# A change to a kernel

A Trainium2 kernel in raw Bass. Each change is traced through the code before it is run; then its result is given, and at the end why.

## The inputs

From the reference program:

~~~python
D_MODEL = 1024
BATCH = 1
SEQ = 1024
DEPTH = 1
CHUNK = 64
HEAD_DIM = 64
NORM_EPS = 1e-6
SB_HEADS = 4
SB_BLOCK = 128
SWA_HEADS = 4
SWA_KV_HEADS = 2
SWA_GROUP = SWA_HEADS // SWA_KV_HEADS
SWA_WINDOW = 128
SWA_WINDOW_CHUNKS = SWA_WINDOW // CHUNK
GLA_HEADS = 4
GLA_DK = 64
GLA_DV = 128
GLA_GATE_RANK = 16
GLA_GATE_TAU = 16.0
SB_W = SB_HEADS * HEAD_DIM
SWA_QW = SWA_HEADS * HEAD_DIM
SWA_KVW = SWA_KV_HEADS * HEAD_DIM
GLA_KW = GLA_HEADS * GLA_DK
GLA_VW = GLA_HEADS * GLA_DV
MIX_W = SB_W + SWA_QW + GLA_VW
IN_SPLITS = (SB_W, SB_W, SB_W, SWA_QW, SWA_KVW, SWA_KVW, GLA_KW, GLA_KW, GLA_VW, GLA_VW, GLA_GATE_RANK)
IN_W = sum(IN_SPLITS)
PEER_HEADS = 8
PEER_KEYS = 128
PEER_EXPERTS = PEER_KEYS * PEER_KEYS
PEER_DQ = 256
PEER_TOPK = 16
PEER_TOKEN_BLOCK = 128
kernel_name = "hybrid_sb_swa_gla_peer_trunk"
F32 = jnp.float32
_drawn_inputs = setup_inputs
def setup_inputs(seed: int = 0) -> dict:
    key = jax.random.key(seed)
    ks = jax.random.split(key, 20)
    n = jax.random.normal
    L, D = DEPTH, D_MODEL
    return {
        "x": n(ks[0], (BATCH, SEQ, D), F32),
        "c": n(ks[1], (BATCH, D), F32),
        "w_ada": n(ks[2], (L, D, 6 * D), F32) * (0.3 * D ** -0.5),
        "b_ada": n(ks[3], (L, 6 * D), F32) * 0.01,
        "g_norm_mix": 1.0 + 0.02 * n(ks[4], (L, D), F32),
        "w_in": n(ks[5], (L, D, IN_W), F32) * D ** -0.5,
        "g_q": 1.0 + 0.02 * n(ks[6], (L, HEAD_DIM), F32),
        "g_k": 1.0 + 0.02 * n(ks[7], (L, HEAD_DIM), F32),
        "sinks": 0.5 * n(ks[8], (L, SWA_HEADS), F32),
        "w_gla_a": n(ks[9], (L, GLA_GATE_RANK, GLA_KW), F32) * GLA_GATE_RANK ** -0.5,
        "b_gla_a": 0.01 * n(ks[10], (L, GLA_KW), F32),
        "g_mix_out": 1.0 + 0.02 * n(ks[11], (L, MIX_W), F32),
        "w_out": n(ks[12], (L, MIX_W, D), F32) * MIX_W ** -0.5,
        "g_norm_ffn": 1.0 + 0.02 * n(ks[13], (L, D), F32),
        "w_peer_q": n(ks[14], (L, D, PEER_HEADS * PEER_DQ), F32) * D ** -0.5,
        "peer_keys": n(ks[15], (L, 2, PEER_KEYS, PEER_DQ // 2), F32) * (PEER_DQ // 2) ** -0.5,
        "peer_u": n(ks[16], (L, PEER_EXPERTS, D), F32) * D ** -0.5,
        "peer_v": n(ks[17], (L, PEER_EXPERTS, D), F32),
    }
def setup_inputs(seed=0):
    import zlib
    import numpy as np
    out = dict(_drawn_inputs(seed))
    spreads = {}
    factors = {'b_ada': 3.414,
     'g_norm_mix': 6.988,
     'g_q': 8.0,
     'g_k': 8.0,
     'sinks': 8.0,
     'w_gla_a': 3.623,
     'b_gla_a': 64.0,
     'g_mix_out': 21.594,
     'g_norm_ffn': 26.198}
    for name, (base, spread) in spreads.items():
        noise = np.random.default_rng([zlib.crc32(name.encode()), seed]).standard_normal(out[name].shape)
        drawn = base * np.exp(spread * noise) if base else spread * noise
        out[name] = __import__('jax').numpy.asarray(drawn.astype(out[name].dtype))
    for name, factor in factors.items():
        out[name] = (out[name] * factor).astype(out[name].dtype)
    return out
~~~

## The kernel

This version passes the check below. Parts that the changes do not touch are left out, as marked.

~~~python
from contextlib import ExitStack
import numpy as np
import concourse.bass as bass
from concourse import mybir
F32 = mybir.dt.float32
F32R = mybir.dt.float32r
U32 = mybir.dt.uint32
ALU = mybir.AluOpType
ACT = mybir.ActivationFunctionType
AX = mybir.AxisListType
P = 128
T = 1024
NT = T // P
D = 1024
KD = D // P
HALF = 512
EPS = 1e-6
HD = 64
H = 4
DV = 128
CHUNK = 64
# ... lines 22 to 24 left out
KEYS = 128
TOPK = 16
# ... lines 27 to 31 left out
TM_SBV, TM_SWQ, TM_SWK, TM_SWV, TM_GV, TM_GG = 0, 256, 512, 640, 768, 1280
QKG = 6
SWA_ORDER = (0, 2, 1, 3)
NA = 4
NB_TILES = NT - NA
TA = NA * P
TBD = NB_TILES * P
PICKS = P * NA
class Steps:
    def __init__(self, eng, sem):
        self.eng, self.sem, self.n = eng, sem, 0
# ... lines 43 to 56 left out
def allocators(nc, ctx):
    def sb(name, shape, dt=F32):
        return ctx.enter_context(nc.sbuf_tensor(name, shape, dt))
    def ps(name, shape, dt=F32):
        return ctx.enter_context(nc.psum_tensor(name, shape, dt))
    def sem(name):
        TAKEN.append(nc.alloc_semaphore(name))
        return TAKEN[-1]
    return sb, ps, sem
class Norm:
    def __init__(self, nc, ctx, k, src, which, hi, lo, tag):
        sb, ps, sem = allocators(nc, ctx)
        self.nc, self.k, self.src, self.which, self.hi, self.lo = nc, k, src, which, hi, lo
        self.x = sb(tag + "x", [P, 4, D])
        self.square = sb(tag + "square", [P, D])
        self.ssq = sb(tag + "ssq", [P, NT])
        self.std = sb(tag + "std", [P, NT])
        self.rstd = sb(tag + "rstd", [P, NT])
        self.eps = sb(tag + "eps", [P, 1])
        self.xn = sb(tag + "xn", [P, 2, D])
        self.full = sb(tag + "full", [P, 2, KD, P])
        self.turned = ps(tag + "turned", [P, 2, KD, P])
        self.x_in = [sem(tag + f"x_in{b}") for b in range(4)]
        (self.ssq_ready, self.std_ready, self.rstd_ready, self.normed, self.turned_ready, self.full_ready,
         self.hi_ready, self.lo_ready, self.eps_ready) = map(
            sem, [tag + n for n in ("ssq_ready", "std_ready", "rstd_ready", "normed", "turned_ready", "full_ready",
                                    "hi_ready", "lo_ready", "eps_ready")])
    def columns(self, parts, n):
        per = NT // len(parts)
        return parts[n // per][:, :, n % per * P:(n % per + 1) * P]
# ... lines 87 to 99 left out
    def split_high(self, act, n):
        act.wait_ge(self.full_ready, n + 1)
        self.nc.scalar.activation(self.columns(self.hi, n), self.full[:, n % 2], ACT.Copy).then_inc(self.hi_ready, 1)
# ... lines 103 to 122 left out
    def split_low(self, pool, n):
        pool.wait_ge(self.hi_ready, n + 1)
        self.nc.gpsimd.tensor_tensor(self.columns(self.lo, n), self.full[:, n % 2],
                                     self.columns(self.hi, n).bitcast(F32), ALU.subtract).then_inc(self.lo_ready, 1)
# ... lines 127 to 176 left out
        sb, ps, sem = allocators(nc, ctx)
# ... lines 178 to 290 left out
        sb, ps, sem = allocators(nc, ctx)
# ... lines 292 to 374 left out
def stick_breaking(nc, k, d, fm, tm, o, w_out):
    units = [(h, j) for h in range(H) for j in range(NT - 1, -1, -1)]
    REST = slice(H * HD, D)
    SQRT_AT = NT + 1
    SCALE_AT = SQRT_AT + 3
    assert SCALE_AT + 2 * NT <= len(units)
    DEPTH = 3
# ... lines 382 to 385 left out
        sb, ps, sem = allocators(nc, ctx)
        soft = sb("sb_soft", [P, DEPTH, T])
        sp_sb = sb("sb_p", [P, 2, T])
        run = sb("sb_run", [P, 2, T])
# ... lines 390 to 595 left out
        sb, ps, sem = allocators(nc, ctx)
# ... lines 597 to 736 left out
        sb, ps, sem = allocators(nc, ctx)
# ... lines 738 to 931 left out
    def __init__(self, d, raw, arrived):
        self.d, self.raw, self.arrived = d, raw, arrived
# ... lines 934 to 936 left out
def project_out(nc, k, d, o, w_out, x1):
    with ExitStack() as ctx:
        sb, ps, sem = allocators(nc, ctx)
        full = sb("po_full", [P, 2, KD, P])
        hi = sb("po_hi", [P, KD, T], F32R)
        lo = sb("po_lo", [P, KD, T], F32R)
# ... lines 943 to 950 left out
        stored = [sem("po_stored0"), sem("po_stored1")]
# ... lines 952 to 957 left out
        with nc.Block() as block:
# ... lines 959 to 975 left out
            def _(act):
                def split_w(s):
                    act.wait_ge(w_in, 16 * (s + 1))
                    nc.scalar.activation(whi[:, s], raw[:], ACT.Copy).then_inc(whi_ready, 1)
                split_w(0)
                for n in range(NT):
# ... lines 982 to 986 left out
                    nc.scalar.activation(full[:, n % 2], turned[:, n % 2], ACT.Copy).then_inc(full_ready, 1)
                    act.wait_ge(full_ready, n + 1)
                    nc.scalar.activation(hi[:, :, n * P:(n + 1) * P], full[:, n % 2], ACT.Copy).then_inc(hi_ready, 1)
            @block.vector
            def _(dve):
# ... lines 992 to 994 left out
                def residual(n):
                    s, t = units[n]
                    dve.wait_ge(y_ready, n + 1)
                    nc.vector.tensor_tensor(gated[:, n % 2], y[:, n % 2], k.gate1[:, s * HALF:(s + 1) * HALF],
                                            ALU.mult).then_inc(gated_ready, 1)
# ... lines 1000 to 1003 left out
                for n in range(NT):
                    dve.wait_ge(hi_ready, n + 1)
                    at = slice(n * P, (n + 1) * P)
# ... lines 1007 to 1016 left out
            def _(pe):
                def turn(n):
# ... lines 1019 to 1025 left out
                for n, (s, t) in enumerate(units):
# ... lines 1027 to 1032 left out
                    for kk in range(KD):
                        for a, b in ((hi, whi), (hi, wlo), (lo, whi)):
                            mm = nc.tensor.matmul(y[:, n % 2], a[:, kk, t * P:(t + 1) * P], b[:, s, kk],
                                                  start=kk == 0 and a is hi and b is whi, stop=kk == KD - 1 and a is lo)
                    mm.then_inc(y_ready, 1)
# ... lines 1038 to 1064 stand in the diff
        self.load(sp, 1, 1)
    def load_and_store(self, sp, n, c, more):
        if more:
# ... lines 1068 to 1079 stand in the diff
            act.wait_ge(self.dots_ready, n - 1)
        self.nc.scalar.activation(self.uhi[:, c], self.u[:, c], ACT.Copy).then_inc(self.uhi_ready, 1)
    def split_low(self, eng, n, c, first):
        eng.wait_ge(self.uhi_ready, n + 1)
        if not first:
            eng.wait_ge(self.dots_ready, n - 1)
        eng.tensor_tensor(self.ulo[:, c], self.u[:, c], self.uhi[:, c].bitcast(F32),
                          ALU.subtract).then_inc(self.ulo_ready, 1)
    def dots(self, pe, n, c, first):
# ... lines 1089 to 1108 stand in the diff
        self.d = d
        self.raw, self.keys, self.iota = sb("ro_raw", [P, 2, KD, P]), sb("ro_keys", [P, 2, KEYS]), sb("ro_iota", [P, TOPK])
        self.w_in, self.const_in = sem("ro_w_in"), sem("ro_const_in")
    def load(self, sp):
        sp.dma_start(self.raw[:], self.d["w_peer_q"][0]).then_inc(self.w_in, 16)
        sp.dma_start(self.keys[:], self.d["peer_keys_T"]).then_inc(self.const_in, 16)
        sp.dma_start(self.iota[:], self.d["iota_rep"][:, 0:TOPK]).then_inc(self.const_in, 16)
def route(nc, k, d, hi, lo, first_T, second_T, gate_T, sparse, acts, inputs):
    ROWS = 3
    SHORT = 4
    WIDE = ROWS * TOPK
    CAND = WIDE + (TOPK - ROWS) * SHORT
    assert all((a + 1) * (b + 1) > TOPK for a in range(ROWS, TOPK) for b in range(SHORT, TOPK))
    LOWEST = -3.0e38
# ... lines 1123 to 1129 stand in the diff
        wlo = sb("ro_wlo", [P, 2, KD, P], F32R)
        qT = sb("ro_qT", [P, 2, T])
        score = sb("ro_score", [P, 2, NT, KEYS])
        rest = sb("ro_rest", [P, NT, KEYS])
# ... lines 1134 to 1144 left out
        pick = sb("ro_pick", [P, NT, TOPK, TOPK])
# ... lines 1146 to 1150 left out
        hi_ready, lo_ready, q_ready, qT_ready, s_ready, score_ready, score_used, shifted_ready, \
            exp_ready, vec = map(sem, ("ro_hi_ready", "ro_lo_ready", "ro_q_ready", "ro_qT_ready",
# ... lines 1153 to 1155 left out
        token_ready, expert_ready = sem("ro_token_ready"), sem("ro_expert_ready")
        LINKS = 26
        with nc.Block() as block:
            @block.sync
            def _(sp):
                ahead.load_first(sp)
                def chunks(h):
                    for c in range(PER_HEAD):
                        ahead.load_and_store(sp, PER_HEAD * h + c, c % 2, True)
# ... lines 1165 to 1167 left out
                with sp.Fori(1, PH - 1) as h:
                    sp.wait_ge(lo_ready, 2 * h + 2)
                    sp.dma_start(raw[:], d["w_peer_q"][bass.ds(h + 1, 1)].rearrange("a p b k c -> (a p) b k c")).then_inc(w_in, 16)
                    chunks(h)
                chunks(PH - 1)
                for n in range(PH * PER_HEAD, ROUTED):
                    ahead.load_and_store(sp, n, n % 2, n < ROUTED - 2)
                ahead.stores_done(sp, ROUTED)
            @block.gpsimd
            def _(pool):
                def split(h, p):
                    pool.wait_ge(hi_ready, 2 * h + p + 1)
                    nc.gpsimd.tensor_tensor(wlo[:, p], raw[:, p], whi[:, p].bitcast(F32),
                                            ALU.subtract).then_inc(lo_ready, 1)
                def head(h, last):
                    for c in range(PER_HEAD):
# ... lines 1184 to 1190 stand in the diff
                with pool.Fori(1, PH - 1) as h:
                    head(h, False)
                head(PH - 1, True)
                for n in range(PH * PER_HEAD, ROUTED):
                    ahead.split_low(pool, n, n % 2, False)
            @block.tensor
            def _(pe):
                pe.wait_ge(const_in, 32)
                def queries(h, p, first):
# ... lines 1200 to 1202 left out
                    for s in range(2):
                        at = slice(s * HALF, (s + 1) * HALF)
# ... lines 1205 to 1218 left out
                def dots(h, pair, first):
                    for c in range(2):
                        ahead.dots(pe, PER_HEAD * h + 2 * pair + c, c, first and pair == 0)
# ... lines 1222 to 1238 left out
                for n, src in enumerate((first_key, second_key, gate)):
                    dst = (q_ps[:], s_ps[:].rearrange("p t c -> p (t c)"), q_ps[:])[n]
# ... lines 1241 to 1248 left out
            def _(act):
                def split(h, p):
                    act.wait_ge(w_in, 16 * h + 16)
                    nc.scalar.activation(whi[:, p], raw[:, p], ACT.Copy).then_inc(hi_ready, 1)
                def head(h, first, last):
# ... lines 1254 to 1263 left out
                    def chunks(pair):
                        for c in range(2):
                            n, turn = PER_HEAD * h + 2 * pair + c, PER_HEAD // 2 * h + pair
                            ahead.gelu(act, n, c, turn, first and pair == 0)
                            ahead.split_high(act, n + 2, c, turn + 1, False)
# ... lines 1269 to 1303 left out
            def _(dve):
                def gates(h, count, signal=None):
# ... lines 1306 to 1313 left out
                def head(h, first):
                    base = 0 if first else h * LINKS - 3
                    done = [0]
                    def link(ins):
                        done[0] += 1
                        ins.then_inc(vec, 1)
                        dve.wait_ge(vec, base + done[0])
                        dve.nop(nofuse=True)
                    def top16(values, at, source, left, end=None):
                        for i in range(2):
                            src = left if i else source
                            part = slice(8 * i, 8 * i + 8)
                            for t in range(NT):
                                last = nc.vector.max(values[:, t, part], src[:, t])
                            link(last)
                            for t in range(NT):
                                last = nc.vector.max_index(at[:, t, part], values[:, t, part], src[:, t])
                            if i == 0:
                                for t in range(NT):
                                    last = nc.vector.match_replace(left[:, t], values[:, t, part], src[:, t], LOWEST)
# ... lines 1334 to 1339 left out
                    if not first:
                        gates(h - 1, base + done[0])
                        done[0] += 3
                        dve.wait_ge(vec, base + done[0])
                    for part, a, z, wide in ((cand[:, :, 0:WIDE], 0, ROWS, TOPK), (cand[:, :, WIDE:], ROWS, TOPK, SHORT)):
                        last = nc.vector.tensor_tensor(part.rearrange("p t (a b) -> p t a b", b=wide),
# ... lines 1346 to 1361 left out
                    for p, dst in ((0, first_key), (1, second_key)):
# ... lines 1363 to 1365 left out
                        link(nc.vector.tensor_tensor(pick[:], pick[:],
                                                     top_key[:, p].unsqueeze(2).to_broadcast([P, NT, TOPK, TOPK]),
                                                     ALU.mult))
                        link(nc.vector.tensor_reduce(dst[:, :, bass.ds(h * TOPK, TOPK)], pick[:], AX.X, ALU.add))
                    assert done[0] == LINKS - (3 if first else 0), done
                dve.wait_ge(const_in, 32)
                head(0, True)
                with dve.Fori(1, PH) as h:
                    head(h, False)
                gates(PH - 1, PH * LINKS - 3, picked)
                nc.vector.scalar_tensor_tensor(expert[:], second_key[:, 0:NA], float(KEYS), first_key[:, 0:NA],
# ... lines 1377 to 1500 stand in the diff
    ST = CH // 2
    NY = 2 * NB_TILES
    HELD = NY // 2
    PER = PICKS // ST
    assert PER == RING
    with ExitStack() as ctx:
        sb, ps, sem = allocators(nc, ctx)
        u = sb("ex_u", [P, 2, KD, P])
        uhi = sb("ex_uhi", [P, 2, KD, P], F32R)
        ulo = sb("ex_ulo", [P, 2, KD, P], F32R)
        v = sb("ex_v", [P, 2, D])
        vhi = sb("ex_vhi", [P, 2, 2, D], F32R)
        vlo = sb("ex_vlo", [P, 2, 2, D], F32R)
        g = sb("ex_g", [P, 2, TBD])
        act_sb = sb("ex_act", [P, 2, TBD])
# ... lines 1516 to 1527 stand in the diff
            y_ready, y_added, held_ready, zeroed, pick_weighted, row_added = map(sem, (
                "ex_uhi_ready", "ex_ulo_ready", "ex_vhi_ready", "ex_vlo_ready", "ex_dots_ready",
# ... lines 1530 to 1544 stand in the diff
                stage(s, s % 2, False, True)
        with nc.Block() as block:
            @block.sync
            def _(sp):
                def load_u(n, c):
                    sp.dma_start(u[:, c], one(d["peer_u"], n, "a p k i -> (a p) k i")).then_inc(u_in[c], 16)
                def load_v(n, c):
                    sp.dma_start(v[:, c], one(d["peer_v"], n, "a i d -> (a i) d")).then_inc(v_in[c], 16)
                def load_g(n, c):
                    if isinstance(n, int):
                        src = scratch[:, :, n].rearrange("b i t -> i b t")
                    else:
                        src = scratch[:, :, bass.ds(n, 1)].rearrange("b i j t -> i b (j t)")
                    sp.dma_start(g[:, c].rearrange("p (b t) -> p b t", b=NB), src).then_inc(g_in[c], 16)
# ... lines 1559 to 1563 left out
                for c in range(2):
                    sp.wait_ge(ulo_ready, c + 1)
                    load_u(2 + c, c)
                def stage(s, b, first, last):
                    for c in range(2):
                        n = 2 * s + c
                        if not last:
                            sp.wait_ge(ulo_ready, n + 3)
                            load_u(n + 4, c)
                        if not last or n + 2 < CH:
                            sp.wait_ge(weighted, n + 1)
                            load_g(n + 2, c)
                            sp.wait_ge(vlo_ready, n + 1)
                            load_v(n + 2, c)
                run(sp, stage)
# ... lines 1579 to 1581 left out
                for t in range(NT):
                    sp.wait_ge(result_ready, t + 1)
                    sp.dma_start(result[t * P:(t + 1) * P, :], total[:, t]).then_inc(stored, 16)
                sp.wait_ge(stored, 16 * NT)
# ... lines 1586 to 1613 stand in the diff
                    pe.wait_ge(uhi_ready, n + 1)
                    if not first:
                        pe.wait_ge(gelu_ready, n - 1)
                    for kk in range(KD):
                        for b in (hi, lo):
                            nc.tensor.matmul(dots[:, c], uhi[:, c, kk], b[:, kk], start=kk == 0 and b is hi, stop=False)
                    pe.wait_ge(ulo_ready, n + 1)
                    for kk in range(KD):
                        mm = nc.tensor.matmul(dots[:, c], ulo[:, c, kk], hi[:, kk], start=False, stop=kk == KD - 1)
# ... lines 1623 to 1640 left out
                def stage(s, b, first, last):
                    for c in range(2):
                        dot_products(2 * s + c, c, first and b == 0)
                        if not first or b:
                            outputs(s - 1, 1 - b, c, first, False)
# ... lines 1646 to 1649 left out
            def _(act):
                def split_u(n, c, turn, first):
                    act.wait_ge(u_in[c], 16 * turn + 16)
                    if not first:
                        act.wait_ge(dots_ready, n - 1)
                    nc.scalar.activation(uhi[:, c], u[:, c], ACT.Copy).then_inc(uhi_ready, 1)
                for c in range(2):
                    split_u(c, c, 0, True)
                def stage(s, b, first, last):
                    for c in range(2):
                        n = 2 * s + c
                        act.wait_ge(v_in[c], 16 * s + 16)
                        if not first:
                            act.wait_ge(held_ready, HELD * s - HELD)
                        nc.scalar.activation(vhi[:, b, c], v[:, c], ACT.Copy).then_inc(vhi_ready, 1)
                        act.wait_ge(dots_ready, n + 1)
                        if not first or b:
                            act.wait_ge(wlo_ready, n - 1)
                        nc.scalar.activation(act_sb[:, c], dots[:, c], ACT.Gelu).then_inc(gelu_ready, 1)
                        if not last or n + 2 < CH:
                            split_u(n + 2, c, s + 1, False)
                        act.wait_ge(weighted, n + 1)
                        nc.scalar.activation(whi[:, b, c], act_sb[:, c], ACT.Copy).then_inc(whi_ready, 1)
                run(act, stage)
            @block.vector
            def _(dve):
                def low_u(n, c, first):
# ... lines 1677 to 1679 left out
                    nc.vector.tensor_tensor(ulo[:, c], u[:, c], uhi[:, c].bitcast(F32), ALU.subtract).then_inc(ulo_ready, 1)
                def add(s, n, first):
                    dst = total[:, NA + (HELD + n) // 2, n % 2 * HALF:(n % 2 + 1) * HALF]
                    dve.wait_ge(y_ready, HELD * s + n + 1)
                    if first:
                        nc.vector.tensor_copy(dst, y[:, n % 2]).then_inc(y_added, 1)
                    else:
                        nc.vector.tensor_tensor(dst, dst, y[:, n % 2], ALU.add).then_inc(y_added, 1)
# ... lines 1688 to 1691 left out
                def weigh(s, c):
                    dve.wait_ge(g_in[c], 16 * s + 16)
                    dve.wait_ge(gelu_ready, 2 * s + c + 1)
                    nc.vector.tensor_tensor(act_sb[:, c], act_sb[:, c], g[:, c], ALU.mult).then_inc(weighted, 1)
                def low_weights(s, b, c):
                    dve.wait_ge(whi_ready, 2 * s + c + 1)
# ... lines 1698 to 1711 stand in the diff
                        dve.wait_ge(row_added, PER * s + i - NA + 1)
# ... lines 1713 to 1718 stand in the diff
                    opening = first and b == 0
                    weigh_picks(s, b, s // 2)
                    for c in range(2):
                        n = 2 * s + c
                        add_row(s, 4 * c, opening)
                        if not first:
                            dve.wait_ge(held_ready, HELD * s - HELD)
                        low_v(s, b, c)
                        add_row(s, 4 * c + 1, opening)
                        weigh(s, c)
                        if not last or n + 2 < CH:
                            low_u(n + 2, c, False)
                        low_weights(s, b, c)
                        if not opening:
                            add(s - 1, 2 * c, first)
                        add_row(s, 4 * c + 2, opening)
# ... lines 1735 to 1741 stand in the diff
                            at = slice(half * HALF, (half + 1) * HALF)
                            last = nc.vector.tensor_tensor(total[:, t, at], held[:, 2 * (t - NA) + half],
                                                           k.gate2[:, at], ALU.mult)
                    else:
                        last = nc.vector.tensor_tensor(total[:, t], total[:, t], k.gate2[:], ALU.mult)
                    last.then_inc(gated, 1)
# ... lines 1748 to 1750 left out
                dve.wait_ge(y_added, HELD * (ST - 1))
                dve.wait_ge(row_added, PICKS)
                for t in range(NT):
                    if t < HELD:
                        add(ST - 1, t, False)
                    if t == NA:
                        dve.wait_ge(held_ready, HELD * ST)
                        dve.wait_ge(y_added, HELD * ST)
# ... lines 1759 to 1761 left out
class Sparse:
    def __init__(self, nc, ctx):
        sb = allocators(nc, ctx)[0]
        self.token = sb("sp_token", [P, NA])
# ... lines 1766 to 1776 stand in the diff
        k.ident = sb("ident", [P, P])
        k.shift, k.scale = sb("shift", [P, 2, KD]), sb("scale", [P, 2, KD])
        k.gate2 = sb("gate2", [P, D])
        with ExitStack() as mix:
# ... lines 1781 to 1785 left out
            with ExitStack() as parts:
                with ExitStack() as normed:
                    hi, lo = (normed.enter_context(nc.sbuf_tensor(n, [P, KD, T], F32R, side="right"))
# ... lines 1789 to 1804 left out
        sparse = Sparse(nc, ctx)
        hi_b, lo_b = sb("h2_hi_b", [P, KD, TBD], F32R), sb("h2_lo_b", [P, KD, TBD], F32R)
        with ExitStack() as picks:
            sbp = allocators(nc, picks)[0]
            hi_a, lo_a = sbp("h2_hi_a", [P, KD, TA], F32R), sbp("h2_lo_a", [P, KD, TA], F32R)
            first_T, second_T, gate_T = (sbp(n, [P, TBD]) for n in ("first_T", "second_T", "gate_T"))
            with ExitStack() as routing:
# ... lines 1812 to 1818 stand in the diff
    def rep(a, shape):
        return np.ascontiguousarray(np.broadcast_to(a, shape))
    def col(a):
# ... lines 1822 to 1876 left out
~~~

## The check

Each version is built for the chip and then run in the instruction-level simulator with its race detector on. The run must end, and the outputs must be finite and agree with the reference within bounds. A version can fail by a data race, a semaphore race, a deadlock, NaN or inf, wrong values, a read of memory that it has not written, or a refusal by the build. The simulator fills memory that was never written with NaN and refuses most reads of bytes that still belong to an earlier tile. The race detector takes semaphore waits and drains, with what follows from them, as order. Queue order serves between TensorE's matmuls and transposes, except in the row-tile case below; on another engine it does not order a compute instruction's write after an earlier compute instruction's read, whatever the distance. It also counts as data races, when nothing orders them, two engines on one PSUM bank and 32-partition quadrant, reads included; two matmuls from different row tiles of one tiling mode into one bank and quadrant; and two Pool instructions in which different Q7 cores both read or both write the same 16 partitions, the cores being counted from each operand's start partition. A wait on an engine's compute instruction covers its earlier compute instructions. Most reads of SBUF or PSUM bytes last written under another tensor's name are refused, padding included.

## Change 1, to the kernel above

~~~diff
--- before.py
+++ after.py
@@ -1038,27 +1038,33 @@
                     if n + 2 < NT:
                         turn(n + 2)
 PER_HEAD = 6
-PER_STEP = 18
-STEPS = 4
 AFTER_HEADS = 8
 ROUTED = PH * PER_HEAD + AFTER_HEADS
-assert ROUTED + STEPS * PER_STEP == KEYS
+LEFT = KEYS - ROUTED
+PASSES = 2
+TP = TA // PASSES
+EARLY = 88
 class Ahead:
-    def __init__(self, nc, ctx, d, hi, lo, acts, tag, base):
+    def __init__(self, nc, ctx, d, hi, lo, acts, tag, wide):
         sb, ps, sem = allocators(nc, ctx)
-        self.nc, self.src, self.hi, self.lo, self.acts, self.base = nc, d["peer_u"], hi, lo, acts, base
+        self.nc, self.src, self.hi, self.lo, self.acts, self.wide = nc, d["peer_u"], hi, lo, acts, wide
+        self.stores = wide // TP
         self.u = sb(tag + "u", [P, 2, KD, P])
         self.uhi = sb(tag + "uhi", [P, 2, KD, P], F32R)
         self.ulo = sb(tag + "ulo", [P, 2, KD, P], F32R)
-        self.out = sb(tag + "act", [P, 2, TA])
-        self.ps = ps(tag + "dots", [P, 2, TA])
+        self.out = sb(tag + "act", [P, 2, wide])
+        self.ps = ps(tag + "dots", [P, 2, HALF])
         self.u_in = [sem(tag + "u_in0"), sem(tag + "u_in1")]
         self.stored = [sem(tag + "stored0"), sem(tag + "stored1")]
         self.uhi_ready, self.ulo_ready, self.dots_ready, self.gelu_ready = (
             sem(tag + n) for n in ("uhi_ready", "ulo_ready", "dots_ready", "gelu_ready"))
+    def chunk(self, n):
+        return n if self.stores == PASSES else ROUTED + n % LEFT
+    def columns(self, n):
+        return slice(0, TA) if self.stores == PASSES else slice(n // LEFT * TP, (n // LEFT + 1) * TP)
     def load(self, sp, n, c):
-        at = n + self.base
-        src = self.src[at] if isinstance(n, int) else self.src[bass.ds(at, 1)].rearrange("a p k i -> (a p) k i")
+        at = self.chunk(n)
+        src = self.src[at] if isinstance(at, int) else self.src[bass.ds(at, 1)].rearrange("a p k i -> (a p) k i")
         sp.dma_start(self.u[:, c], src).then_inc(self.u_in[c], 16)
     def load_first(self, sp):
         self.load(sp, 0, 0)
@@ -1068,12 +1074,15 @@
             sp.wait_ge(self.ulo_ready, n + 1)
             self.load(sp, n + 2, c)
         sp.wait_ge(self.gelu_ready, n + 1)
-        at = n + self.base
-        dst = self.acts[at] if isinstance(n, int) else self.acts[bass.ds(at, 1)].rearrange("a i t -> (a i) t")
-        sp.dma_start(dst, self.out[:, c]).then_inc(self.stored[c], 16)
-    def stores_done(self, sp, count):
+        at = self.chunk(n)
+        for i in range(self.stores):
+            part = i if self.stores == PASSES else n // LEFT
+            dst = self.acts[part][at] if isinstance(at, int) else \
+                self.acts[part][bass.ds(at, 1)].rearrange("a i t -> (a i) t")
+            sp.dma_start(dst, self.out[:, c, i * TP:(i + 1) * TP]).then_inc(self.stored[c], 16)
+    def stores_done(self, eng, count):
         for c in range(2):
-            sp.wait_ge(self.stored[c], 16 * count // 2)
+            eng.wait_ge(self.stored[c], 16 * self.stores * count // 2)
     def split_high(self, act, n, c, turn, first):
         act.wait_ge(self.u_in[c], 16 * turn + 16)
         if not first:
@@ -1089,20 +1098,21 @@
         pe.wait_ge(self.uhi_ready, n + 1)
         if not first:
             pe.wait_ge(self.gelu_ready, n - 1)
+        dst, cols = self.ps[:, c, 0:self.wide], self.columns(n)
         for kk in range(KD):
             for b in (self.hi, self.lo):
-                self.nc.tensor.matmul(self.ps[:, c], self.uhi[:, c, kk], b[:, kk],
+                self.nc.tensor.matmul(dst, self.uhi[:, c, kk], b[:, kk, cols],
                                       start=kk == 0 and b is self.hi, stop=False)
         pe.wait_ge(self.ulo_ready, n + 1)
         for kk in range(KD):
-            mm = self.nc.tensor.matmul(self.ps[:, c], self.ulo[:, c, kk], self.hi[:, kk],
+            mm = self.nc.tensor.matmul(dst, self.ulo[:, c, kk], self.hi[:, kk, cols],
                                        start=False, stop=kk == KD - 1)
         mm.then_inc(self.dots_ready, 1)
     def gelu(self, act, n, c, turn, first):
         act.wait_ge(self.dots_ready, n + 1)
         if not first:
-            act.wait_ge(self.stored[c], 16 * turn)
-        self.nc.scalar.activation(self.out[:, c], self.ps[:, c], ACT.Gelu).then_inc(self.gelu_ready, 1)
+            act.wait_ge(self.stored[c], 16 * self.stores * turn)
+        self.nc.scalar.activation(self.out[:, c], self.ps[:, c, 0:self.wide], ACT.Gelu).then_inc(self.gelu_ready, 1)
 class RouteInputs:
     def __init__(self, nc, ctx, d):
         sb, ps, sem = allocators(nc, ctx)
@@ -1123,7 +1133,7 @@
     with ExitStack() as ctx:
         sb, ps, sem = allocators(nc, ctx)
         first_key, second_key, gate = (sb(n, [P, NT, P]) for n in ("first_key", "second_key", "pick_gate"))
-        ahead = Ahead(nc, ctx, d, hi[0], lo[0], acts, "ra_", 0)
+        ahead = Ahead(nc, ctx, d, hi[0], lo[0], acts, "ra_", TA)
         expert = sb("ro_expert", [P, NA, P])
         raw, keys, iota, w_in, const_in = inputs.raw, inputs.keys, inputs.iota, inputs.w_in, inputs.const_in
         whi = sb("ro_whi", [P, 2, KD, P], F32R)
@@ -1184,7 +1194,9 @@
                         ahead.split_low(pool, PER_HEAD * h + c, c % 2, isinstance(h, int) and h == 0 and c < 2)
                         if c % 2 and c < 4 and not last:
                             split(h + 1, c // 2)
-                nc.gpsimd.iota(sparse.token[:], [[P, NA]], 0, 1, True).then_inc(token_ready, 1)
+                per = TP // P
+                for part in range(PASSES):
+                    nc.gpsimd.iota(sparse.token[:, part * per:(part + 1) * per], [[P, per]], 0, 1, True).then_inc(token_ready, 1)
                 for p in range(2):
                     split(0, p)
                 head(0, False)
@@ -1377,124 +1389,111 @@
                                                ALU.mult, ALU.add).then_inc(expert_ready, 1)
                 dve.wait_ge(expert_ready, 1)
                 dve.wait_ge(picked, 1)
-                dve.wait_ge(token_ready, 1)
+                dve.wait_ge(token_ready, PASSES)
                 nc.vector.tensor_copy(sparse.row[:].rearrange("p q t -> p t q"), expert[:])
                 for t in range(NA):
-                    nc.vector.tensor_scalar(sparse.place[:, :, t], expert[:, t], float(TA), sparse.token[:, t:t + 1],
+                    nc.vector.tensor_scalar(sparse.place[:, :, t], expert[:, t], float(TP), sparse.token[:, t:t + 1],
                                             ALU.mult, ALU.add)
                 nc.vector.tensor_copy(sparse.gate[:].rearrange("p q t -> p t q"), gate[:, 0:NA])
 TB = 64
 NB = TBD // TB
 TG = 8
-def gate_matrix(nc, d, hi, lo, first_T, second_T, gate_T, scratch, acts):
+def fetch(nc, acts, sparse, t, q):
+    part = t * P // TP
+    return nc.gpsimd.indirect_dma_start(
+        sparse.pick[:, q, t:t + 1], None, acts[part][:].rearrange("a i t -> (a i t)").unsqueeze(1),
+        bass.IndirectOffsetOnAxis(ap=sparse.place[:, q, t:t + 1], axis=0))
+def gate_matrix(nc, d, hi, lo, first_T, second_T, gate_T, scratch, acts, sparse):
     with ExitStack() as ctx:
         sb, ps, sem = allocators(nc, ctx)
-        ahead = Ahead(nc, ctx, d, hi, lo, acts, "ga_", ROUTED)
+        ahead = Ahead(nc, ctx, d, hi, lo, acts, "ga_", TP)
         iota = sb("gm_iota", [P, P])
         a_hot = sb("gm_a_hot", [P, 2, TG, P])
         b_hot = sb("gm_b_hot", [P, 2, TG, P])
         out = sb("gm_out", [P, 2, KEYS, TB])
         prod = ps("gm_prod", [P, 2, TG, P])
         stored = [sem("gm_stored0"), sem("gm_stored1")]
-        iota_in, a_hot_ready, prod_ready, placed, b_gated = map(sem, (
-            "gm_iota_in", "gm_a_hot_ready", "gm_prod_ready", "gm_placed", "gm_b_gated"))
+        iota_in, a_hot_ready, prod_ready, placed, b_gated, early_in = map(sem, (
+            "gm_iota_in", "gm_a_hot_ready", "gm_prod_ready", "gm_placed", "gm_b_gated", "gm_early_in"))
         GPB = TB // TG
-        GPI = 2 * GPB
-        assert STEPS == NB // 2
-        slots = [c * GPI // PER_STEP for c in range(PER_STEP)]
-        def chunks_at(g):
-            return [c for c, s in enumerate(slots) if s == g]
-        def lows_at(g):
-            return [c for c, s in enumerate(slots) if max(s - 1, 0) == g]
+        GROUPS = TBD // TG
+        FIRST = GROUPS * 5 // 8
+        JOBS = PASSES * LEFT
+        slots = [n * FIRST // LEFT if n < LEFT else FIRST + (n - LEFT) * (GROUPS - FIRST) // LEFT for n in range(JOBS)]
+        def jobs_at(g):
+            return [n for n, slot in enumerate(slots) if slot == g]
+        def lows_at(g, a, z):
+            return [n for n, slot in enumerate(slots) if max(slot - 1, 0) == g and a <= n < z]
         with nc.Block() as block:
             @block.sync
             def _(sp):
                 sp.dma_start(iota[:], d["iota_rep"]).then_inc(iota_in, 16)
                 ahead.load_first(sp)
-                def chunks(step, last):
-                    for c in range(PER_STEP):
-                        ahead.load_and_store(sp, PER_STEP * step + c, c % 2, not last or c < PER_STEP - 2)
-                chunks(0, False)
-                with sp.Fori(1, STEPS - 1) as step:
-                    chunks(step, False)
-                chunks(STEPS - 1, True)
-                ahead.stores_done(sp, STEPS * PER_STEP)
+                for n in range(JOBS):
+                    ahead.load_and_store(sp, n, n % 2, n < JOBS - 2)
+                ahead.stores_done(sp, JOBS)
                 for b in range(2):
-                    sp.wait_ge(stored[b], 16 * STEPS)
+                    sp.wait_ge(stored[b], 16 * NB // 2)
             @block.gpsimd
             def _(pool):
-                def block_pair(step, first):
-                    for g in range(GPI):
-                        for c in lows_at(g):
-                            ahead.split_low(pool, PER_STEP * step + c, c % 2, first and c < 2)
-                block_pair(0, True)
-                with pool.Fori(1, STEPS) as step:
-                    block_pair(step, False)
+                for n in range(LEFT):
+                    ahead.split_low(pool, n, n % 2, n < 2)
+                ahead.stores_done(pool, LEFT)
+                for q in range(EARLY):
+                    for t in range(TP // P):
+                        fetch(nc, acts, sparse, t, q).then_inc(early_in, 16)
+                pool.wait_ge(early_in, 16 * EARLY * TP // P)
             @block.tensor
             def _(pe):
-                def block_pair(step, first):
-                    for g in range(GPI):
-                        pe.wait_ge(a_hot_ready, GPI * step + g + 1)
-                        pe.wait_ge(b_gated, GPI * step + g + 1)
-                        if not first or g >= 2:
-                            pe.wait_ge(placed, GPI * step + g - 1)
-                        for t in range(TG):
-                            mm = nc.tensor.matmul(prod[:, g % 2, t], a_hot[:, g % 2, t], b_hot[:, g % 2, t],
-                                                  start=True, stop=True)
-                        mm.then_inc(prod_ready, 1)
-                        for n in chunks_at(g):
-                            ahead.dots(pe, PER_STEP * step + n, n % 2, first and n < 2)
-                block_pair(0, True)
-                with pe.Fori(1, STEPS) as step:
-                    block_pair(step, False)
+                for g in range(GROUPS):
+                    pe.wait_ge(a_hot_ready, g + 1)
+                    pe.wait_ge(b_gated, g + 1)
+                    if g >= 2:
+                        pe.wait_ge(placed, g - 1)
+                    for t in range(TG):
+                        mm = nc.tensor.matmul(prod[:, g % 2, t], a_hot[:, g % 2, t], b_hot[:, g % 2, t],
+                                              start=True, stop=True)
+                    mm.then_inc(prod_ready, 1)
+                    for n in jobs_at(g):
+                        ahead.dots(pe, n, n % 2, n < 2)
             @block.scalar
             def _(act):
                 for c in range(2):
                     ahead.split_high(act, c, c, 0, True)
-                def block_pair(step, first, last):
-                    for g in range(GPI):
-                        b = g // GPB
-                        act.wait_ge(prod_ready, GPI * step + g + 1)
-                        if not first and g % GPB == 0:
-                            act.wait_ge(stored[b], 16 * step)
-                        at = slice(g % GPB * TG, (g % GPB + 1) * TG)
-                        nc.scalar.activation(out[:, b, :, at].rearrange("p j t -> p t j"), prod[:, g % 2],
-                                             ACT.Copy).then_inc(placed, 1)
-                        if g % GPB == GPB - 1:
-                            act.wait_ge(placed, GPI * step + g + 1)
-                            dst = scratch[2 * step + b] if isinstance(step, int) else \
-                                scratch[bass.ds(2 * step + b, 1)].rearrange("a p j t -> (a p) j t")
-                            act.dma_start(dst, out[:, b]).then_inc(stored[b], 16)
-                        for n in chunks_at(g):
-                            turn = PER_STEP // 2 * step + n // 2
-                            ahead.gelu(act, PER_STEP * step + n, n % 2, turn, first and n < 2)
-                            if not last or n < PER_STEP - 2:
-                                ahead.split_high(act, PER_STEP * step + n + 2, n % 2, turn + 1, False)
-                block_pair(0, True, False)
-                with act.Fori(1, STEPS - 1) as step:
-                    block_pair(step, False, False)
-                block_pair(STEPS - 1, False, True)
+                for g in range(GROUPS):
+                    block_of, b = g // GPB, g // GPB % 2
+                    act.wait_ge(prod_ready, g + 1)
+                    if g % GPB == 0 and block_of >= 2:
+                        act.wait_ge(stored[b], 16 * (block_of // 2))
+                    at = slice(g % GPB * TG, (g % GPB + 1) * TG)
+                    nc.scalar.activation(out[:, b, :, at].rearrange("p j t -> p t j"), prod[:, g % 2],
+                                         ACT.Copy).then_inc(placed, 1)
+                    if g % GPB == GPB - 1:
+                        act.wait_ge(placed, g + 1)
+                        act.dma_start(scratch[block_of], out[:, b]).then_inc(stored[b], 16)
+                    for n in jobs_at(g):
+                        ahead.gelu(act, n, n % 2, n // 2, n < 2)
+                        if n + 2 < JOBS:
+                            ahead.split_high(act, n + 2, n % 2, n // 2 + 1, False)
             @block.vector
             def _(dve):
                 dve.wait_ge(iota_in, 16)
                 numbers = iota[:].unsqueeze(1).to_broadcast([P, TG, P])
-                def block_pair(step, first):
-                    for g in range(GPI):
-                        at = bass.ds(2 * TB * step + TG * g, TG)
-                        def spread(a):
-                            return a.unsqueeze(2).to_broadcast([P, TG, P])
-                        if not first or g >= 2:
-                            dve.wait_ge(prod_ready, GPI * step + g - 1)
-                        for t in range(TG):
-                            token = bass.ds(2 * TB * step + TG * g + t, 1)
-                            last = nc.vector.tensor_scalar(b_hot[:, g % 2, t], iota[:], second_T[:, token],
-                                                           gate_T[:, token], ALU.is_equal, ALU.mult)
-                        last.then_inc(b_gated, 1)
-                        nc.vector.tensor_tensor(a_hot[:, g % 2], numbers, spread(first_T[:, at]),
-                                                ALU.is_equal).then_inc(a_hot_ready, 1)
-                block_pair(0, True)
-                with dve.Fori(1, STEPS) as step:
-                    block_pair(step, False)
+                for g in range(GROUPS):
+                    if g >= 2:
+                        dve.wait_ge(prod_ready, g - 1)
+                    for t in range(TG):
+                        token = slice(TG * g + t, TG * g + t + 1)
+                        last = nc.vector.tensor_scalar(b_hot[:, g % 2, t], iota[:], second_T[:, token],
+                                                       gate_T[:, token], ALU.is_equal, ALU.mult)
+                    last.then_inc(b_gated, 1)
+                    nc.vector.tensor_tensor(a_hot[:, g % 2], numbers,
+                                            first_T[:, TG * g:TG * g + TG].unsqueeze(2).to_broadcast([P, TG, P]),
+                                            ALU.is_equal).then_inc(a_hot_ready, 1)
+                    for n in lows_at(g, LEFT, JOBS):
+                        if n == LEFT:
+                            dve.wait_ge(ahead.ulo_ready, LEFT)
+                        ahead.split_low(nc.vector, n, n % 2, False)
 RING = 8
 def experts(nc, k, d, hi, lo, total, scratch, acts, sparse, x1, result):
     CH = KEYS
@@ -1516,12 +1515,12 @@
         whi = sb("ex_whi", [P, 2, 2, TBD], F32R)
         wlo = sb("ex_wlo", [P, 2, 2, TBD], F32R)
         ring = sb("ex_ring", [P, RING, D])
-        pick = sb("ex_pick", [P, P, NA])
         dots = ps("ex_dots", [P, 2, TBD])
         held = ps("ex_held", [P, HELD, HALF])
         y = ps("ex_y", [P, 2, HALF])
         u_in, v_in, g_in, pick_in = ([sem(f"ex_{n}_in{c}") for c in range(2)] for n in ("u", "v", "g", "pick"))
         row_in = [sem(f"ex_row_in{i}") for i in range(RING)]
+        rest_in, early_weighted = sem("ex_rest_in"), sem("ex_early_weighted")
         x1_in = [sem(f"ex_x1_in{i}") for i in range(RING)]
         gated, result_ready, stored = map(sem, ("ex_gated", "ex_result_ready", "ex_stored"))
         uhi_ready, ulo_ready, vhi_ready, vlo_ready, dots_ready, gelu_ready, weighted, whi_ready, wlo_ready, \
@@ -1530,15 +1529,26 @@
                 "ex_gelu_ready", "ex_weighted", "ex_whi_ready", "ex_wlo_ready", "ex_y_ready", "ex_y_added",
                 "ex_held_ready", "ex_zeroed", "ex_pick_weighted", "ex_row_added"))
         rows = d["peer_v"].rearrange("a i d -> (a i) d")
-        places = acts[:].rearrange("a i t -> (a i t)").unsqueeze(1)
-        picks, weights, gates = (a[:].rearrange("p q t -> p (q t)") for a in (sparse.place, pick, sparse.gate))
+        pick, gates = sparse.pick, sparse.gate
+        weights = pick[:].rearrange("p q t -> p (q t)")
         which = sparse.row[:].rearrange("p q t -> p (q t)")
+        QS = PER // NA
+        OWN = TP // P
+        REST = [(t, q) for q in range(EARLY, P) for t in range(OWN)]
+        PER_REST = 3
+        HALFWAY = ST // 4
+        assert PER_REST * (2 * HALFWAY - 2) >= len(REST) and QS * 2 * HALFWAY <= EARLY
         def one(a, n, pattern):
             return a[n] if isinstance(n, int) else a[bass.ds(n, 1)].rearrange(pattern)
-        def run(eng, stage):
+        def run(eng, stage, halfway=None):
             stage(0, 0, True, False)
             stage(1, 1, True, False)
-            with eng.Fori(1, ST // 2 - 1) as pair:
+            with eng.Fori(1, HALFWAY) as pair:
+                for b in range(2):
+                    stage(2 * pair + b, b, False, False)
+            if halfway:
+                halfway()
+            with eng.Fori(HALFWAY, ST // 2 - 1) as pair:
                 for b in range(2):
                     stage(2 * pair + b, b, False, False)
             for s in range(ST - 2, ST):
@@ -1586,28 +1596,29 @@
             @block.gpsimd
             def _(pool):
                 def element(s, i):
-                    nc.gpsimd.indirect_dma_start(
-                        weights[:, i:i + 1], None, places,
-                        bass.IndirectOffsetOnAxis(ap=picks[:, i:i + 1], axis=0)).then_inc(pick_in[s % 2], 16)
+                    fetch(nc, acts, sparse, OWN + i % OWN, QS * s + i // OWN).then_inc(pick_in[s % 2], 16)
                 def row(s, i):
                     nc.gpsimd.indirect_dma_start(
                         ring[:, i], None, rows,
                         bass.IndirectOffsetOnAxis(ap=which[:, RING * s + i:RING * s + i + 1], axis=0)
                     ).then_inc(row_in[i], 16)
                 for i in range(PER):
-                    element(0, i)
+                    if i < PER // 2:
+                        element(0, i)
                     row(0, i)
-                for i in range(PER):
-                    element(1, PER + i)
+                for i in range(PER // 2):
+                    element(1, i)
                 for s in range(ST):
                     for i in range(RING):
                         if s + 1 < ST:
                             pool.wait_ge(row_added, RING * s + i + 1)
                             row(s + 1, i)
-                        if s + 2 < ST:
+                        if s + 2 < ST and i % 2 == 0:
                             if i == 0:
                                 pool.wait_ge(pick_weighted, s + 1)
-                            element(s + 2, PER * (s + 2) + i)
+                            element(s + 2, i // 2)
+                        elif i // 2 < PER_REST and PER_REST * s + i // 2 < len(REST):
+                            fetch(nc, acts, sparse, *REST[PER_REST * s + i // 2]).then_inc(rest_in, 16)
             @block.tensor
             def _(pe):
                 def dot_products(n, c, first):
@@ -1698,14 +1709,20 @@
                     nc.vector.tensor_tensor(wlo[:, b, c], act_sb[:, c], whi[:, b, c].bitcast(F32),
                                             ALU.subtract).then_inc(wlo_ready, 1)
                 def weigh_picks(s, b, turn):
-                    at = bass.ds(PER * s, PER)
-                    dve.wait_ge(pick_in[b], 16 * PER * turn + 16 * PER)
-                    nc.vector.tensor_tensor(weights[:, at], weights[:, at], gates[:, at], ALU.mult).then_inc(pick_weighted, 1)
+                    at = bass.ds(QS * s, QS)
+                    dve.wait_ge(pick_in[b], 16 * (PER // 2) * turn + 16 * (PER // 2))
+                    nc.vector.tensor_tensor(pick[:, at, OWN:NA], pick[:, at, OWN:NA], gates[:, at, OWN:NA],
+                                            ALU.mult).then_inc(pick_weighted, 1)
+                def weigh_own(a, z):
+                    nc.vector.tensor_tensor(pick[:, a:z, 0:OWN], pick[:, a:z, 0:OWN], gates[:, a:z, 0:OWN],
+                                            ALU.mult).then_inc(early_weighted, 1)
                 def add_row(s, i, first):
                     t = i % NA
                     dve.wait_ge(row_in[i], 16 * s + 16)
                     if i == 0:
                         dve.wait_ge(pick_weighted, s + 1)
+                    if first and i == 0:
+                        dve.wait_ge(early_weighted, 1)
                     if first and i < NA:
                         dve.wait_ge(zeroed, 1)
                     else:
@@ -1713,6 +1730,7 @@
                     nc.vector.scalar_tensor_tensor(total[:, t], ring[:, i], weights[:, bass.ds(PER * s + i, 1)],
                                                    total[:, t], ALU.mult, ALU.add).then_inc(row_added, 1)
                 nc.vector.memset(total[:, 0:NA], 0.0).then_inc(zeroed, 1)
+                weigh_own(0, EARLY)
                 for c in range(2):
                     low_u(c, c, True)
                 def stage(s, b, first, last):
@@ -1735,7 +1753,11 @@
                         add_row(s, 4 * c + 3, opening)
                         if not opening:
                             add(s - 1, 2 * c + 1, first)
-                run(dve, stage)
+                def rest():
+                    dve.wait_ge(rest_in, 16 * len(REST))
+                    weigh_own(EARLY, P)
+                    dve.wait_ge(early_weighted, 2)
+                run(dve, stage, rest)
                 def finish(t):
                     if t in range(NA, NA + HELD // 2):
                         for half in range(2):
@@ -1766,11 +1788,12 @@
         self.row = sb("sp_row", [P, P, NA], U32)
         self.place = sb("sp_place", [P, P, NA], U32)
         self.gate = sb("sp_gate", [P, P, NA])
+        self.pick = sb("sp_pick", [P, P, NA])
 def trunk(nc, d, out):
     TAKEN.clear()
     x1 = nc.dram_tensor("x1_scratch", [T, D], F32)
     gates = nc.dram_tensor("gate_scratch", [NB, P, KEYS, TB], F32)
-    acts = nc.dram_tensor("act_scratch", [KEYS, P, TA], F32)
+    acts = [nc.dram_tensor(f"act_scratch{i}", [KEYS, P, TP], F32) for i in range(PASSES)]
     with ExitStack() as ctx:
         sb, ps, sem = allocators(nc, ctx)
         k = Kept()
@@ -1812,7 +1835,7 @@
                 first = RouteInputs(nc, routing, d)
                 modulated_norm(nc, k, x1, 1, (hi_a, hi_b), (lo_a, lo_b), "n2_", first.load)
                 route(nc, k, d, (hi_a, hi_b), (lo_a, lo_b), first_T, second_T, gate_T, sparse, acts, first)
-            gate_matrix(nc, d, hi_a, lo_a, first_T, second_T, gate_T, gates, acts)
+            gate_matrix(nc, d, hi_a, lo_a, first_T, second_T, gate_T, gates, acts, sparse)
         total = sb("total", [P, NT, D])
         experts(nc, k, d, hi_b, lo_b, total, gates, acts, sparse, x1, out)
 def _layout(inputs):
~~~

### Trace

1. The hunks in order.
 - Constants: `PER_STEP` and `STEPS` go; `LEFT`, `PASSES`, `TP`, `EARLY` come.
 - `Ahead`: width argument, `chunk`, `columns`, one or two stores per chunk, `stores_done` on any engine, dots and gelu over `wide` columns.
 - `route`: `Ahead(..., TA)`, two `iota` instructions, `token_ready` waited at 2, `place` scaled by `TP`.
 - New `fetch`, an indirect load into `sparse.pick` from `acts[part]`.
 - `gate_matrix`: rolled loops become 64 unrolled groups with 144 jobs; low splits of jobs 72 and up stand on Vector, those below 72 stay on Pool; Pool does early fetches on `early_in`.
 - `experts`: `ex_pick` is gone; `rest_in` and `early_weighted` are new; picks are split into own and later halves; `run` gains `halfway`.
 - `Sparse` gains `sp_pick`; `trunk` makes two `act_scratch` tensors.

2. Constants. The removed assert gives `ROUTED + 4 * 18 == 128`, so `ROUTED` is 56 and `LEFT` is 72. `TA` = `TBD` = 512, `TP` = 256. In `route`, `stores` = 2; in `gate_matrix`, `stores` = 1. `self.ps` stays [P, 2, 512], so each slot is one 2 KiB bank and a 256-column output stays inside it.

3. Do the route stores still balance? Each chunk adds 32 to `stored[c]`. `gelu` waits for `16 * 2 * turn`: chunk 2 waits for 32, which is both halves of chunk 0. At the end, `16 * 2 * 56 // 2` = 896 = 28 * 32. The two DMAs share a semaphore, but each wait asks for everything issued on it so far, since the store of chunk n follows `gelu(n)`. This closes.

4. Places. Each `iota` writes two columns, p and p + 128. `place` = expert * 256 + local token, below 4,194,304, so exact in fp32. `fetch` takes `part = t * P // TP`: t of 0 and 1 read `acts[0]`, 2 and 3 read `acts[1]`. The layout `a i t` matches. `dve.wait_ge(token_ready, PASSES)` covers both iotas.

5. Are the early fetches in `gate_matrix` ordered after the stores of pass 0? `ahead.stores_done(pool, LEFT)` waits for 16 * 72 // 2 = 576 on each semaphore. Could the store of job 72 fill in for job 70's? That store follows `gelu(72)`, which first waits `stored[0] >= 16 * 36` = 576. The count cannot be met early. Chunks below 56 were stored before `route` ended. `early_in` is waited at 16 * 88 * 256 // 128 = 2816 = 176 * 16. This closes.

6. The schedule in `gate_matrix`. `GROUPS` = 64, `FIRST` = 40.
 - Jobs below 72 have slot `n * 40 // 72`: job 0 in 0, job 36 in 20, jobs 69 and 70 in 38, job 71 in 39 (2840 // 72).
 - Jobs from 72 have slot `40 + (n - 72) * 24 // 72`: jobs 72, 73, 74 in 40, jobs 75 to 77 in 41, job 143 in 63.
 - `lows_at` uses `max(slot - 1, 0) == g`, so Vector does the low splits of 72, 73 and 74 in its trip g = 39.

7. Two engines increment `ulo_ready`: can a wait be met by the wrong one? Vector runs `dve.wait_ge(ahead.ulo_ready, LEFT)` before job 72, so its first increment makes 73, after Pool's 72. That is ordered.
 Can Pool reach 72? Its last split, n = 71, needs `uhi_ready` 72 and `dots_ready` 70. `dots(69)` and `gelu(69)` sit in slot 38, and Vector has already supplied the hots for group 38. Pool finishes.

8. Is each of Vector's three splits at g = 39 reachable? At that point `a_hot_ready` = 40 and `b_gated` = 40.
 - n = 72: `eng.wait_ge(self.uhi_ready, n + 1)` asks 73, given by `split_high(72)` after `gelu(70)` in slot 38. `dots_ready` 71 is `dots(70)`, slot 38. Met.
 - n = 73: `uhi_ready` 74 comes after `gelu(71)`, slot 39; `dots_ready` 72 is `dots(71)`. TensorE enters group 39 with `a_hot_ready` 40, which is present. Met.
 - n = 74: `uhi_ready` 75 is `split_high(74)`, issued by ScalarE after `gelu(72)`, in `jobs_at(40)`. `dots_ready` 73 is `dots(72)`, also in `jobs_at(40)`.

9. Can slot 40 start while Vector waits in g = 39? TensorE runs `pe.wait_ge(a_hot_ready, g + 1)` with g = 40, so it needs 41, before it comes to `ahead.dots(pe, n, ...)` for job 72. The 41st increment of `a_hot_ready` is Vector's `tensor_tensor` in trip g = 40, which stands behind `split_low(74)` in Vector's stream. ScalarE at g = 40 waits `prod_ready` 41, also from TensorE's group 40, before `gelu(72)`.
 Could something else supply `uhi_ready` 75? The count is two opening splits plus one per gelu; after `gelu(0)` to `gelu(71)` it is 74. No other line increments it. Could `dots_ready` be 73? After `dots(71)` it is 72. So Vector waits on ScalarE and TensorE, and both wait on Vector's next trip. The cycle depends on no timing.
 The old code had the same `max(s - 1, 0)` rule, but on Pool, which produced nothing that TensorE's next group needed. On Vector, with three jobs in a slot and only two buffers, the third job's split needs the first job's dots from the next group.

10. The rest, briefly. In `experts`, stage s uses picks 2s and 2s + 1. The first half ends at stage 31, pick 63, below 88. `REST` has 40 * 2 = 80 entries; three per s are issued by s = 26, before `rest()` waits 1280 ahead of stage 32, and `row_added` for those trips arrives from earlier stages. `pick_in` gains 64 per stage, matching `16 * (PER // 2)`. `early_weighted` orders the own columns. No cycle is seen there.

11. Space. `sp_pick` adds 2 KiB per partition in `route`, is matched in `experts` by the removed `ex_pick`, and is offset in `gate_matrix` by 2 KiB less of `ga_act`. The `route` total cannot be formed because some allocations are left out; the printed ones leave room below the 208 KiB the Trainium skill's SBUF page calls usable. The new indirect loads keep the old [P, 1] operand form.

12. Weighing. The cross-pass store wait, the two-engine `ulo_ready` and the pick halves all close. The fault met first, and on every schedule, is Vector's `split_low(74)` in trip 39: it waits for `dots_ready` 73 and `uhi_ready` 75, which lie behind `a_hot_ready` 41, itself incremented only in Vector's trip 40. The forecast is that `gate_matrix` stops there and the run does not end.

Verdict before the run: it deadlocks (chance of passing: 3 in 100).

### Result

The version deadlocked.

~~~text
DeadlockException: Deadlock detected!
simulate(): machine quiescent with 5 timeline(s) still parked — deadlock:
  Core 0: DVE waits for ACT, ACT waits for PE, PE waits for DVE.
  The program has branches, so an instruction said to be still to come may never run.
  Core 0: DVE is stuck at I-15120 (EventSemaphore, just before kernel.py:1095): ga_uhi_ready (Sem142) is 74 and must be >= 75. ACT I-14236 (Activation, kernel.py:1090) would add 1, but comes 5 instructions after I-14229, where ACT is stuck; 69 more instructions would add to it.
  Core 0: ACT is stuck at I-14229 (EventSemaphore, just before kernel.py:1469): gm_prod_ready (Sem150) is 40 and must be >= 41. PE I-11501 (Matmult, kernel.py:1454) would add 1, but comes 8 instructions after I-11493, where PE is stuck; 23 more instructions would add to it.
  Core 0: PE is stuck at I-11493 (EventSemaphore, just before kernel.py:1454): gm_a_hot_ready (Sem149) is 40 and must be >= 41. DVE I-15131 (TensorTensor, kernel.py:1490) would add 1, but comes 10 instructions after I-15120, where DVE is stuck; 23 more instructions would add to it.
  Core 0: SP is stuck at I-8077 (DMACopy, kernel.py:1082): ga_gelu_ready (Sem145) is 72 and must be >= 73. ACT I-14233 (Activation, kernel.py:1115) would add 1, but comes 3 instructions after I-14229, where ACT is stuck; 71 more instructions would add to it.
  ... the rest is left out
~~~

## Trying a fix

Steps 8 and 9 found it: `ga_uhi_ready` 74 of 75 stops DVE in trip 39, `gm_prod_ready` 40 of 41 ACT, and `gm_a_hot_ready` 40 of 41 PE. The cut message suffices. Vector's low splits must follow the hots of their own slot; only `lows_at` needs changing.

~~~diff
--- before.py
+++ after.py
@@ -1424,5 +1424,5 @@
             return [n for n, slot in enumerate(slots) if slot == g]
         def lows_at(g, a, z):
-            return [n for n, slot in enumerate(slots) if max(slot - 1, 0) == g and a <= n < z]
+            return [n for n, slot in enumerate(slots) if slot == g and a <= n < z]
         with nc.Block() as block:
             @block.sync
~~~

In trip 40 Vector first raises `a_hot_ready` to 41, then splits 72 and 73. TensorE can run `dots(72)`, ScalarE `gelu(72)` and `split_high(74)`, giving 73 and 75 for split 74. Every later slot closes likewise, through job 143 in slot 63. Counts and space do not move. The remaining risk is a hidden fault in the early fetches or in `experts`, which the failed run never reached; their printed waits balance. Chance of passing: 86 in 100.

The patched version passed the check.

The run confirms that `slot == g` cures the cycle; the patched version was not run on a chip. It gives up the one-group lead of Vector's splits. "must follow" is too wide: of a slot's three splits only the third needs it. "the early fetches [...] which the failed run never reached" is unsupported: SP's wait for 73 is job 72's, so stores 70 and 71 were issued and Pool's wait for 576 could be met.

## Why change 1 failed

The deciding rule comes from the code: an engine cannot reach an increment that stands behind its own unmet wait. Before the change all low splits of `gate_matrix` stood on Pool, which raises neither `a_hot_ready` nor `b_gated`, so Vector's hots ran ahead of them. The cycle depends on no timing, so a chip would hang too (not run). The Trainium skill's page on hangs lists unsatisfiable semaphore waits as a cause.

The trace in hindsight. The trace's verdict was right. Steps 8 and 9 decided it; step 6 set up the slots. Step 9 has one false clause: Pool "produced nothing that TensorE's next group needed". `dots` waits `pe.wait_ge(self.ulo_ready, n + 1)`, which Pool's splits increment. What Pool did not produce was `a_hot_ready` or `b_gated`. Step 11's remark that the printed allocations leave room in `route` was a guess over left-out lines; the patched version, with the same allocations, settles that the kernel builds.

To carry over. When work that waits on other engines moves onto an engine that also feeds them, work out for the last job of a slot which group its awaited increments belong to, and check that this engine's own increments for that group stand before the wait, above all where a slot holds more jobs than there are buffers.
